# A change to a kernel

A Trainium2 kernel in raw Bass. Each change is traced through the code before it is run; then its result is given, and at the end why.

## The inputs

From the reference program:

~~~python
D_MODEL = 1024
BATCH = 1
SEQ = 256
DEPTH = 2
GRID_W = 64
CTX_LEN = 256
HEAD_DIM = 64
MIX_WIDTH = D_MODEL
N_MIX_HEADS = MIX_WIDTH // HEAD_DIM
N_DIR = 2
RET_HEADS = N_MIX_HEADS // 4
RET_WIDTH = RET_HEADS * HEAD_DIM
RET_CHUNK = 128
GDN_HEADS = N_MIX_HEADS // 4
GDN_WIDTH = GDN_HEADS * HEAD_DIM
GDN_CHUNK = 64
GDN_CONV = 5
SWA_HEADS = N_MIX_HEADS - RET_HEADS - GDN_HEADS
SWA_KV_HEADS = SWA_HEADS // 4
SWA_GROUP = SWA_HEADS // SWA_KV_HEADS
SWA_WIDTH = SWA_HEADS * HEAD_DIM
SWA_KV_WIDTH = SWA_KV_HEADS * HEAD_DIM
WINDOW = 128
ATTN_BLOCK = 128
ROPE_BASE = 10000.0
RET_COLS = 4 * RET_WIDTH
GDN_COLS = 4 * GDN_WIDTH + 2 * N_DIR * GDN_HEADS
SWA_COLS = SWA_WIDTH + 2 * SWA_KV_WIDTH
IN_COLS = RET_COLS + GDN_COLS + SWA_COLS
DENSE_FF = 2816
N_EXPERTS = 8
TOP_K = 2
EXPERT_FF = 3584
MOE_BLOCK = 128
N_DENSE_LAYERS = (DEPTH + 1) // 2
N_MOE_LAYERS = DEPTH // 2
EPS = 1e-6
kernel_name = 'hybrid_retention_deltanet_swa_moe_dit'
~~~

The reference program's inputs, by name, type and shape:

~~~text
x: float32 [1, 256, 1024]
c: float32 [1, 1024]
ctx: float32 [1, 256, 1024]
c_ctx: float32 [1024]
ada_w: float32 [2, 1024, 6144]
ada_b: float32 [2, 6144]
norm1_g: float32 [2, 1024]
w_in: float32 [2, 1024, 2832]
ret_decay: float32 [2, 2, 4]
ret_gn_g: float32 [2, 256]
gdn_conv_w: float32 [2, 5, 768]
gdn_a_log: float32 [2, 2, 4]
gdn_dt_bias: float32 [2, 2, 4]
gdn_norm_g: float32 [2, 64]
swa_sink: float32 [2, 8]
w_out: float32 [2, 1024, 1024]
norm2_g: float32 [2, 1024]
ffn_w1: float32 [1, 1024, 2816]
ffn_w3: float32 [1, 1024, 2816]
ffn_w2: float32 [1, 2816, 1024]
router_w: float32 [1, 1024, 8]
moe_w1: float32 [1, 8, 1024, 3584]
moe_w3: float32 [1, 8, 1024, 3584]
moe_w2: float32 [1, 8, 3584, 1024]
final_g: float32 [1024]
~~~

## The kernel

This version passes the check below. Parts that the changes do not touch are left out, as marked.

~~~python
from contextlib import ExitStack
import numpy as np
import concourse.bass as bass
from concourse import mybir
F32 = mybir.dt.float32
I32 = mybir.dt.int32
ALU = mybir.AluOpType
ACT = mybir.ActivationFunctionType
AX_X = mybir.AxisListType.X
P = 128
D = 1024
DT = D // P
# ... lines 13 to 27 left out
SPILL = 5
# ... lines 29 to 119 left out
    def mark(self, name, key, n=1):
        self.count[name] = self.count.get(name, 0) + n
        assert (name, key) not in self.at, (name, key)
        self.at[name, key] = self.count[name]
        return self.sem(name), n
    def when(self, name, key):
        if self.known is None:
            return self.sem(name), 1
        return self.sem(name), self.known.at[name, key]
# ... lines 129 to 133 left out
def build(nc, A, out, ctab, known):
    ctx = ExitStack()
    with ctx:
        L = Ledger(nc, ctx, known)
        mark, when = L.mark, L.when
        def sb(name, n, dt=F32):
            return ctx.enter_context(nc.sbuf_tensor(name, [P, n], dt))
# ... lines 141 to 157 left out
        psum = [ctx.enter_context(nc.psum_tensor(f"bank{i}", [P, 512], F32)) for i in range(8)]
# ... lines 159 to 249 left out
        def squares(n):
            if n == 3:
                return work[:, 2 * D:2 * D + DT * TOK].rearrange("p (k n) -> p k n", k=DT)
# ... lines 253 to 309 left out
        osb = work[:, 0:2048]
# ... lines 311 to 328 left out
        spare = table[:, CONST["diff"][0]:CONST["diff"][0] + 2 * D]
        side = (work[:, 0:2 * D], spare)
# ... lines 331 to 338 left out
        def rows_bank(u, q):
            return psum[6 + q if type(u) is int and u == 0 else q]
# ... lines 341 to 343 left out
        def sml(n):
            sm_at[0] += n
            return small[:, sm_at[0] - n:sm_at[0]]
        ab = sml(64)
        spz, spe, spl = sml(32), sml(32), sml(32)
        gl = sml(32)
        beta = sml(32)
        gex = sml(128)
        gcs = sml(32)
        kdf = sml(32)
        bgf = sml(32)
        sdec_at = sm_at[0]
        sdec = sml(32)
        ssq = sml(32)
        mx, nmx, rsm, es, den = (sml(UNITS) for _ in range(5))
        lgt, lsum, l256, ln1, ealog = sml(8), sml(4), sml(8), sml(4), sml(8)
        sink8 = sml(8)
        root, rstd = sml(TT), sml(TT)
        hroot = sml(16).rearrange("p (t i q) -> p t i q", t=TT, i=2)
        assert sm_at[0] <= 616, sm_at
        router = sb("router", 64)[:, :].rearrange("p (k e) -> p k e", k=DT)
        rt = small[:, 0:352]
        rt_at = [0]
        def rts(n):
            rt_at[0] += n
            return rt[:, rt_at[0] - n:rt_at[0]]
        lgts = rts(16).rearrange("p (t e) -> p t e", t=2)
        sel = rts(16).rearrange("p (t e) -> p t e", t=2)
        wexp = rts(16).rearrange("p (t e) -> p t e", t=2)
        less, cmp1, cmp2 = (rts(64).rearrange("p (e f) -> p e f", e=8) for _ in range(3))
        rank, over, nm1, wsum, place, intf = rts(8), rts(8), rts(2), rts(2), rts(24), rts(EXPERTS + SPILL)
        nm4, over2, at2, n_spill, n_spill2 = rts(SPILL), rts(8), rts(8), rts(1), rts(1)
# ... lines 376 to 381 stand in the diff
        gate_rows = table[:, same_at + 512:same_at + 768]
        assert centre_at + 512 <= CONST["eye"][0] and same_at + 768 <= CONST["tri"][0]
        assert GROUPS[PLAN[LAST][0]] == 1 and len(PLAN[LAST][1]) == 1 and GROUPS[PLAN[ROWS_AT][0]] == 1 and len(PLAN[ROWS_AT][1]) == 1
        def x_rows(t, q):
            return xT[:, 2 * (2 * t + q):2 * (2 * t + q) + 2, CTX:TOK]
        power = rt[:, 0:4].rearrange("p (t q) -> p t q", t=2)
        final_root, final_rstd = rt[:, 4:6], rt[:, 6:8]
        states = tmpB[:, 0:256].rearrange("p (d i n) -> p d i n", d=2, i=2)
        decayed = tmpB[:, 256:512].rearrange("p (d i n) -> p d i n", d=2, i=2)
        vnew = tmpA[:, 0:256]
        BOTH = [(t, d) for t in range(TT) for d in range(2)]
        def step_decay(n):
            at = [2 * (4 * d + t) * 2 + 2 * c for d, (t, c) in enumerate(steps(d)[n] for d in range(2))]
            apart = at[1] - at[0]
            x = small[:, sdec_at + at[0]:sdec_at + at[0] + 2 * apart].rearrange("p (d x) -> p d x", d=2)
            return x[:, :, 0:2].unsqueeze(3).broadcast_to([P, 2, 2, HD])
        VEC = [vecT[:, l * P:(l + 1) * P] for l in range(2)]
        modv = [m[:, :].rearrange("p (m v) -> p m v", v=2) for m in mods]
        condv = cond[:, :].rearrange("p (k n) -> p k n", k=DT)
        loads = []
        where = {}
        def load(key, s, pieces):
            loads.append((key, s, pieces))
            where[key] = s
        def wtile(ap, c0, n):
            return ap[:, c0:c0 + n].rearrange("(k p) n -> p k n", p=P)
        def kslot(s, n=512):
            return slot(s)[:, 0:DT * n].rearrange("p (k n) -> p k n", k=DT)
        def first_ada(s):
            return slot(s).rearrange("p (k n) -> p k n", k=4)
        def load_ada(l, n, s):
            load(("ada", l, n), s, [(kslot(s), wtile(A["ada_w"][l], n * 512, 512))])
# ... lines 414 to 454 left out
        (moe_sel_ready, moe_gathered, moe_rows_ready, moe_spread, moe_spread_ready, moe_silu_ready,
         moe_hid_ready, moe_hidT_ready, moe_y_ready, moe_scattered, moe_added, ints_ready,
         out_stored, moe_picks, last_rows_made, last_rows_kept, row_tiles_done) = [
             ctx.enter_context(nc.semaphore(n)) for n in (
# ... lines 459 to 462 left out
        x_scattered = [ctx.enter_context(nc.semaphore(f"x_scattered{t}")) for t in range(2)]
# ... lines 464 to 550 left out
        def up_bank(u, kind, g):
            return psum[1 if groups(u) == 1 and kind == "w3" else g]
# ... lines 553 to 563 left out
        def open_bank(pe, key, b):
# ... lines 565 to 569 left out
            return psum[b]
# ... lines 571 to 579 left out
        def bank(key):
            return psum[L.noted("bank", key, 0)]
# ... lines 582 to 596 left out
            def step(ins):
                n[0] += 1
                ins.then_inc(sem, 1)
            def settle():
                eng.wait_ge(sem, n[0])
            return step, settle
        @block.sync
        def _(sp):
            for t in range(TT):
                src = A["ctx"] if t < 2 else A["x"]
                sp.dma_start(xin[:, t * D:(t + 1) * D], src[0, (t % 2) * P:(t % 2 + 1) * P, :])\
                    .then_inc(*mark("x_in", t, 16))
            held = {}
            for key, s, pieces in loads:
                if key == ("sq", 0):
                    sp.dma_start(table[:, NEARLY:NCONST], ctab[:, NEARLY:NCONST])\
                        .then_inc(*mark("table_in", "all", 16))
                if s in held:
                    sp.wait_ge(*when(*L.noted("released", held[s], ("bank_full0", "-"))))
                if key in SUMS_LEAVE:
                    sp.wait_ge(*when(*L.noted("released", SUMS_LEAVE[key], ("bank_full0", "-"))))
                if key in AFTER_PHASE:
                    sp.wait_ge(phase_done, 4 * AFTER_PHASE[key])
                for i, (dst, src) in enumerate(pieces):
                    sp.dma_start(dst, src).then_inc(
# ... lines 622 to 624 left out
            def expert(u, e):
# ... lines 626 to 631 left out
                for n, (kind, c, b) in order:
                    dst = memory(u, n)
                    if first_item and before_load(u, n) == 0:
                        if n == UNREAD[0]:
                            sp.wait_ge(*full(("u", 1, 3)))
                        elif n == BESIDE[0]:
                            for d in range(2):
                                sp.wait_ge(*when("kd", (1, d, steps(d)[6][0])))
                        elif n == 0:
                            for d in range(2):
                                sp.wait_ge(*full(("go", 1, d, steps(d)[7][0])))
                        s = fixed_place[n][1] % RING // SLOT
                        if n not in BESIDE and s in held:
                            sp.wait_ge(*when(*L.noted("released", held[s], ("bank_full0", "-"))))
                    else:
                        sp.wait_ge(moe_used, before_load(u, n))
                    if kind == "w2":
                        dst = dst.rearrange("p (q n) -> p q n", q=2)
                        row = FIRST_COL[c] + 2 * P * b
                        src = w2[bass.ds(e, 1), row:row + 2 * P, :].rearrange("o (p q) n -> p (o q) n", q=2)
                    else:
                        we = w1e if kind == "w1" else w3e
                        src = we[:, b, FIRST_COL[c]:FIRST_COL[c] + 4 * STRIP[c]]
                    sp.dma_start(dst, src).then_inc(piece_sem(u, n), 16)
            for s in range(2, NSLOT):
                held.pop(s, None)
            UNREAD = (2, 3, 7, 12)
            BESIDE = tuple(n for n in range(len(stream(PLAN[0][1]))) if fixed_place[n][0] is not None and before_load(0, n) == 0)
            assert sorted(2 * SLOT + base for base in (0, 8192, GDIR, GDIR + 8192)) == \
                sorted(fixed_place[n][1] % RING for n in UNREAD)
            for u in range(STATIC):
                if u == 1:
                    sp.wait_ge(ints_ready, 1)
                i = column(u)
                expert(u, sp.value_load(ints[0:1, i:i + 1], min_val=0, max_val=EXPERTS - 1) if i else 0)
            n_over = sp.value_load(ints[0:1, 0:1], min_val=0, max_val=SPILL)
            with sp.Fori(0, SPILL) as o:
                with sp.If(o < n_over):
                    e = sp.value_load(ints[0:1, bass.ds(o + EXPERTS, 1)], min_val=0, max_val=EXPERTS - 1)
                    sp.wait_ge(moe_used, pieces_before(o + STATIC))
# ... lines 672 to 678 stand in the diff
        @block.tensor
        def _(pe):
            rot = [0]
            ada_bank = [None]
            def product(key, banks=range(8)):
                banks = [b for b in banks if b != ada_bank[0]]
                rot[0] += 1
                return open_bank(pe, key, banks[rot[0] % len(banks)])
            def mm(o, w, x, start=True, stop=True):
                return nc.tensor.matmul(o, w, x, start=start, stop=stop)
            def turn(o, x, n=P):
                return nc.tensor.transpose(o, x, ident[0:n, 0:n])
            def keep_busy(n, banks=range(8)):
                banks = [b for b in banks if b != ada_bank[0]]
                b = banks[(rot[0] + 1) % len(banks)]
                if uses[b]:
                    pe.wait_ge(L.sem(f"bank_read{b}"), uses[b])
                for _ in range(n):
                    mm(psum[b][:, 0:256], ident, table[:, 0:256])
            def turn_vectors(l):
                pe.wait_ge(*when(f"vec_in{l}", l))
                o = product(("vec", l))
                turn(o[:, 0:NVEC], vrows[0:NVEC, l * P:(l + 1) * P], NVEC).then_inc(*filled(("vec", l)))
            ada_at = [0]
            def ada_first():
                i = ada_at[0]
                m, half, j = i // 4, i // 2 % 2, 2 * (i // 4) + i % 2
                key, piece = ("ada", 0, 0), ("ada_first", m, half)
                if i == 0:
                    open_bank(pe, key, 5)
                if i % 2 == 0:
                    pe.wait_ge(*weights(piece))
                for c in range(4):
                    ins = mm(psum[5][32 * c:32 * c + 32, :], condv[:, 4 * half + c, 6 - 2 * j:38 - 2 * j],
# ... lines 713 to 719 left out
            def ada(count):
                for _ in range(count):
# ... lines 722 to 733 left out
                    for c in range(4):
                        k = 4 * half + c
                        ins = mm(psum[5][32 * c:32 * c + 32, :], condv[:, k, 6 - 2 * j:38 - 2 * j],
# ... lines 737 to 768 left out
            def norm(n, lo=0):
# ... lines 770 to 779 left out
                pe.wait_ge(*when("inverse_root", n))
# ... lines 781 to 795 left out
            def late_half():
# ... lines 797 to 803 left out
                o, w = psum[L.at["bank", key]], kslot(where[source])
# ... lines 805 to 895 left out
            def window(l):
# ... lines 897 to 918 left out
                def values(j):
# ... lines 920 to 923 left out
                    o = psum[L.at["bank", key]]
# ... lines 925 to 935 left out
                for j in range(len(pairs) + LAG + 1):
                    if l and j == 0:
                        keep_busy(5, banks)
                    if j < len(pairs):
                        scores(j)
                    if l and j == 0:
                        keep_busy(3, banks)
# ... lines 943 to 948 left out
                    if l == 0 and j == LAG:
                        keep_busy(6, banks)
# ... lines 951 to 954 left out
                    if len(pairs) <= j < len(pairs) + (2 if l else 3):
                        if j == len(pairs) + 1 - l:
                            keep_busy(4 if l else 2, range(6))
# ... lines 958 to 960 left out
                    if j == len(pairs):
                        gate_sums(l)
                        if l:
                            keep_busy(3, banks)
# ... lines 965 to 989 left out
            def retention(l):
# ... lines 991 to 1024 left out
                if l == 0:
                    keep_busy(4, range(6))
                    ada(2)
                head_scale("r", l, osq2, range(6))
            def head_scale(which, l, squared, banks):
                tiles = range(needed(l) // P, TT)
                if l or which == "g":
                    keep_busy(2, banks)
# ... lines 1033 to 1041 left out
                if l:
                    keep_busy(1, banks)
                pe.wait_ge(*when("head_inverse", (which, l)))
                for i in range(2):
                    o = product((which + "scale", l, i), banks)
# ... lines 1047 to 1050 left out
                    ins.then_inc(*filled((which + "scale", l, i)))
                if which == "g" and l == 0:
                    out_project_early(1)
            def delta_prepare(l):
# ... lines 1055 to 1068 left out
                for t in range(TT):
                    key = ("qkt", l, t)
                    if l == 0 and t == 0:
                        keep_busy(3, unread)
# ... lines 1073 to 1093 left out
            def out_channel_part(c, ks):
                w = kslot(where["wo", 1, c // 4])
                for k in ks:
                    ins = mm(psum[L.at["bank", ("woe", 1, c)]][:, early_columns(c)], w[:, k, (c % 4) * P:(c % 4 + 1) * P],
# ... lines 1098 to 1113 left out
            def delta(l):
# ... lines 1115 to 1133 left out
                if l:
                    keep_busy(2, R6)
# ... lines 1136 to 1227 left out
                keep_busy(2, R6)
# ... lines 1229 to 1256 left out
                for n in range(8):
# ... lines 1258 to 1276 left out
                    for d, (t, c) in enumerate(at_step):
# ... lines 1278 to 1283 left out
                        for i in range(2):
                            at = i * P + c * CHUNK
                            for p in range(2):
                                hp = slice(p * HD, p * HD + HD)
                                ins = mm(psum[6 + d][hp, at:at + CHUNK], states[hp, d, i, :],
# ... lines 1289 to 1308 left out
                    for i in range(2):
                        for d, (t, c) in enumerate(at_step):
# ... lines 1311 to 1314 left out
                            for p in range(2):
                                h = 2 * i + p
                                ins = mm(psum[6 + d][p * HD:p * HD + HD, at:at + CHUNK],
# ... lines 1318 to 1336 left out
            def out_project(l, lo):
                for i in range(2):
                    pe.wait_ge(*when("mixed", (l, i)))
                for n in range(2):
                    pe.wait_ge(*weights(("wo", l, n)))
                    for c in range(4):
                        m = 4 * n + c
                        if l == 0 and m < EARLY:
                            for k in (2, 3):
                                ins = mm(psum[L.at["bank", ("wo", 0, m)]][:, :], kslot(where["wo", 0, 0])[:, k, m * P:(m + 1) * P], oT[:, k, :], False, k == 3)
# ... lines 1347 to 1396 left out
            def project_by_half():
                pe.wait_ge(*weights(("gqk", 1)))
                w = [kslot(where[name, 1]) for name in ("gqk", "gvz")]
                def channel(c, cols, ks=range(DT)):
                    o = psum[L.at["bank", ("gc", 1, c)]]
# ... lines 1402 to 1415 left out
                spread_root(("rstd", 2), when("inverse_root", 2), (2, 3))
# ... lines 1417 to 1427 left out
            def ffn():
                for half, (f0, f1) in enumerate(FF_PARTS):
                    for f in range(f0, f1, 2):
                        pe.wait_ge(*weights(("up", f)))
                        (a11, a12), (a21, a22) = blocks(f)
                        for w in range(2):
# ... lines 1434 to 1439 left out
                            if u == (0, 0):
# ... lines 1441 to 1445 left out
                                spread_root(("rstd", 1), when("inverse_root", 1), (2, 3))
# ... lines 1447 to 1474 left out
                    for p in range(DT // 2):
# ... lines 1476 to 1482 left out
                        def down(name, a, x, ks=range(n)):
# ... lines 1484 to 1486 left out
                            o = psum[L.at["bank", key]]
# ... lines 1488 to 1524 left out
            for k in range(DT):
                o = product(("x", k))
                for t in range(TT):
                    ins = turn(o[:, t * P:(t + 1) * P], xin[:, t * D + k * P:t * D + (k + 1) * P])
# ... lines 1529 to 1534 left out
            keep_busy(2)
            ada(2)
            keep_busy(1, range(6))
            ada_turn(0, 0)
            keep_busy(4)
# ... lines 1540 to 1549 left out
                delta_prepare(l)
                if l == 0:
                    ada(1)
                phase_enter(2 * l + 1)
                if l == 0:
                    ada_turn(1, 0)
                delta(l)
                delta_finish(l)
                if l == 0:
                    ada_turn(1, 2)
                    assert ada_at[0] == 48
                phase_leave(("gscale", l, 1))
                if l == 0:
                    phase_enter(2)
                ada_bank[0] = None
                out_project(l, needed(l))
                if l == 0:
                    ffn()
            for q in range(2):
                for t in range(2):
                    key = ("row", t, q)
                    o = product(key)
                    for j in range(4):
                        ins = turn(o[:, j * P:(j + 1) * P], xT[:, 4 * q + j, CTX + t * P:CTX + (t + 1) * P])
                    ins.then_inc(*filled(key))
                if q == 0:
                    keep_busy(1)
            pe.wait_ge(*when("router", "chosen"))
            o = product("places")
            mm(o[:, 0:8], const("before"), sel[:, 0, :])
            mm(o[:, 8:16], const("ones"), sel[:, 0, :], True, False)
            mm(o[:, 8:16], const("before"), sel[:, 1, :], False, True).then_inc(*filled("places"))
# ... lines 1582 to 1588 stand in the diff
                for q in range(2):
                    pe.wait_ge(*drained(("row", t, q)))
            def gather(u):
                n = GROUP * groups(u)
                for q in range(2):
                    for j in range(4):
                        for t in range(2):
                            ins = mm(rows_bank(u, q)[:, j * P:j * P + n],
                                     token_row(t, 4 * q + j)[:, 0],
                                     pick[:, t * P:t * P + n], t == 0, t == 1)
                    ins.then_inc(moe_gathered, 1)
            def scatter(u):
                pe.wait_ge(moe_y_ready, u + 1)
                pe.wait_ge(moe_spread_ready, u + 1)
                G = groups(u)
                for g in range(G):
                    for half in range(2):
                        for j in range(4):
                            rows_of = slice(GROUP * j, GROUP * j + GROUP)
                            ins = mm(psum[4 + j][:, half * 256:(half + 1) * 256],
                                     yrow[rows_of, g * 256 + half * P:g * 256 + (half + 1) * P],
                                     spread[rows_of, g * 256:(g + 1) * 256], g == 0 and half == 0, g == G - 1 and half == 1)
                ins.then_inc(moe_scattered, 1)
            def gain_and_gate():
                for q in range(2):
                    for j in range(4):
                        k = 4 * q + j
                        ins = mm(psum[2 + q][:, j * P:(j + 1) * P], VEC[1][:, V_FIN + k:V_FIN + k + 1].to_broadcast([P, P]), ident,
                                 j == 0, j == 3)
                    ins.then_inc(last_rows_made, 1)
                for k in range(DT):
                    j, at = k // 2, k % 2 * P
                    ins = mm(psum[5][GROUP * j:GROUP * (j + 1), at:at + P], modv[1][:, 40 + k, 0:1].to_broadcast([P, GROUP]), ident,
                             k % 2 == 0, k % 2 == 1)
                ins.then_inc(last_rows_made, 1)
            def turn_x():
                for (t, q), b in OUT_BANK.items():
                    if b == 0:
                        pe.wait_ge(moe_hid_ready, multiplied_before(LAST) + 1)
                    for j in range(4):
                        mm(psum[b][:, j * P:(j + 1) * P], xT[:, 4 * q + j, CTX + t * P:CTX + (t + 1) * P], ident, j == 0, False)
            def scatter_rows(u):
# ... lines 1631 to 1637 left out
                if again:
                    for (t, q), b in OUT_BANK.items():
                        mm(psum[b][:, :].rearrange("p (a b) -> p a b", a=2), ident, x_rows(t, q), True, False)
                for g in range(G):
                    for turn_of in range(2):
                        if g or turn_of:
                            pe.wait_ge(row_tiles_done, rounds_before(u) + 4 * (2 * g + turn_of))
                        for (t, q), b in OUT_BANK.items():
# ... lines 1646 to 1648 left out
                            mm(psum[b][:, j % 2 * 256:(j % 2 + 1) * 256],
                               spread[rows_of, g * 256 + t * P:g * 256 + (t + 1) * P],
                               yrow[rows_of, g * 256:(g + 1) * 256], False, last)                                .then_inc(x_scattered[t] if last else row_tiles_done, 1)
            def item(u, deferred):
# ... lines 1653 to 1685 left out
                def down(i, between={}):
                    c = cs[i]
                    last = down_pieces(c) - 1
                    for b in range(last + 1):
# ... lines 1690 to 1693 left out
                        for q, g in by_group if b == 0 else sorted(by_group):
                            if (b, q) == (0, 0):
                                pe.wait_ge(moe_hidT_ready, done0 + (i * G + g + 1))
                            for s in range(4):
                                ins = mm(psum[6 + g // 2][GROUP * s:GROUP * (s + 1), g % 2 * 256:(g % 2 + 1) * 256],
# ... lines 1699 to 1703 left out
                        if is_static(u) and u == LAST and last - 4 <= b < last:
                            for _ in range(3 if b < last - 1 else 2):
                                mm(psum[1][:, 0:256], ident, table[:, 0:256])
                def turn_spread():
# ... lines 1708 to 1710 left out
                    for x in range(2 * G):
                        g, t = divmod(x, 2)
                        ins = turn(psum[4 + x // 4][:, x % 4 * P:(x % 4 + 1) * P],
# ... lines 1714 to 1746 left out
            n_over = pe.value_load(ints[0:1, 0:1], min_val=0, max_val=SPILL)
            with pe.Fori(0, SPILL) as o:
                with pe.If(o < n_over):
# ... lines 1750 to 1755 left out
        def _(act):
            step, settle = stepper(act, "act_step")
            def fn(o, i, f, **kw):
                return nc.scalar.activation(o, i, f, **kw)
# ... lines 1760 to 1780 left out
            for k in range(1, DT, 2):
                act.wait_ge(*full(("x", k)))
                fn(xT[:, k, :], bank(("x", k))[:, :], ACT.Copy).then_inc(*read(("x", k)))
# ... lines 1784 to 1797 left out
            def ada_rows(l, g):
# ... lines 1799 to 1801 left out
                fn(arow[:, :], bank(("ada", l, g))[:, :], ACT.Copy).then_inc(*read(("ada", l, g)))
            def norm(n, lo=0):
# ... lines 1804 to 1813 left out
                fn(root[:, lo // P:TT], bank(("ss", n))[:, lo // P:TT], ACT.Sqrt, bias=eps, scale=1.0 / D)\
# ... lines 1815 to 1821 left out
                if n == 0:
                    for k in range(DT):
                        act.wait_ge(*when("normed", (n, k)))
                        fn(hT[:, k, 0:CTX], hT[:, k, 0:CTX], ACT.Identity, bias=mod[:, k, 1:2],
                           scale=mod[:, DT + k, 1:2]).then_inc(*mark("mod_ctx", (n, k)))
                    return
                for k in range(DT):
                    act.wait_ge(*when("normed", (n, k)))
                    if lo == 0:
                        step(fn(hT[:, k, 0:CTX], hT[:, k, 0:CTX], ACT.Identity,
                                bias=mod[:, k, 1:2], scale=mod[:, DT + k, 1:2]))
                    fn(hT[:, k, CTX:TOK], hT[:, k, CTX:TOK], ACT.Identity, bias=mod[:, k, 0:1],
                       scale=mod[:, DT + k, 0:1]).then_inc(*mark("mod", (n, k)))
            def norm_by_half():
# ... lines 1836 to 1843 left out
                def modulate(k, cols, s, name, at):
                    fn(hT[:, k, cols], hT[:, k, cols], ACT.Identity, bias=mod[:, k, s:s + 1],
                       scale=mod[:, DT + k, s:s + 1]).then_inc(*mark(name, at))
# ... lines 1847 to 1852 left out
                fn(root[:, 0:2], bank(("ss_ctx", 1))[:, 0:2], ACT.Sqrt, bias=eps, scale=1.0 / D).then_inc(*read(("ss_ctx", 1)))
# ... lines 1854 to 1863 left out
                fn(first[0], bank(key)[:, 0:CTX], ACT.Copy).then_inc(*read(key))
                key = ("ss", 1)
                act.wait_ge(*full(key))
                fn(root[:, 2:4], bank(key)[:, 2:4], ACT.Sqrt, bias=eps, scale=1.0 / D).then_inc(*read(key))
# ... lines 1868 to 1872 left out
                fn(first[1], bank(key)[:, 0:CTX], ACT.Copy).then_inc(*read(key))
            def norm_after_ffn():
# ... lines 1875 to 1880 left out
                def modulate(k, cols, s, ready, name):
                    act.wait_ge(*ready)
                    fn(hT[:, k, cols], hT[:, k, cols], ACT.Identity, bias=mod[:, k, s:s + 1],
                       scale=mod[:, DT + k, s:s + 1]).then_inc(*mark(name, (2, k)))
# ... lines 1885 to 1888 left out
                fn(root[:, 0:2], bank(key)[:, 0:2], ACT.Sqrt, bias=eps, scale=1.0 / D).then_inc(*read(key))
# ... lines 1890 to 1896 left out
                fn(root[:, 2:4], bank(key)[:, 2:4], ACT.Sqrt, bias=eps, scale=1.0 / D).then_inc(*read(key))
                for k in range(DT):
                    modulate(k, lat_cols, 0, when("normed", (2, k)), "mod")
            def first_products(lo, hi):
                for i in range(lo, hi):
# ... lines 1902 to 1906 left out
                    fn(in_first[i % 2], bank(key)[:, 0:CTX], ACT.Copy).then_inc(*read(key))
            def project(l):
# ... lines 1909 to 1911 left out
                for c in range(6 if l else 0):
# ... lines 1913 to 1915 left out
                    fn(cin[:, c, s0:2, 2:258], bank(key)[:, s0 * CTX:TOK].rearrange("p (s n) -> p s n", n=CTX),
                       ACT.Copy).then_inc(*read(key))
# ... lines 1918 to 1936 left out
                step(fn(spe, spe, ACT.Exp, scale=-1.0))
                for d in range(2):
                    step(fn(beta[:, 16 * d:16 * d + 16].rearrange("p (t h) -> p t h", t=TT),
                            ab.rearrange("p (t c) -> p t c", t=TT)[:, :, 8 + 4 * d:12 + 4 * d], ACT.Exp, scale=-1.0))
# ... lines 1941 to 1943 left out
            def decays(l, h):
# ... lines 1945 to 1947 left out
                step(fn(m[:, 0:512], const("diff"), ACT.Exp, scale=lgt[:, h:h + 1], bias=l256[:, h:h + 1]))
                fn(growth(h), const("diff"), ACT.Exp, scale=ln1[:, h:h + 1], bias=l256[:, 4 + h:5 + h])\
                    .then_inc(*mark("decays_exp", (l, h)))
            def window(l):
                pairs = window_pairs(l)
                def turned(j):
                    nk = CTX if pairs[j][1] < 2 else TOK
                    for p in range(2):
                        key = ("pt", l, j, p)
                        act.wait_ge(*full(key))
                        fn(pT(j, p)[:, 0:nk], bank(key)[:, 0:nk], ACT.Copy).then_inc(*read(key))
                def out_tile(m):
# ... lines 1960 to 1963 left out
                    if l:
                        fn(oT[:, 3 + m:5 + m, CTX:TOK], bank(key)[:, :].rearrange("p (c n) -> p c n", c=2), ACT.Copy)\
                            .then_inc(*read(key))
                    else:
                        fn(oT[:, 4 + m, :], bank(key)[:, :], ACT.Copy).then_inc(*read(key))
                for j in range(len(pairs) + LAG + 2):
# ... lines 1970 to 1974 left out
                    if j < len(pairs):
# ... lines 1976 to 1978 left out
                        for p in range(2):
# ... lines 1980 to 1983 left out
                            fn(prob(i, nk), bank(("sc", l, j, p))[:, 0:nk], ACT.Exp, scale=SCALE, bias=nmx[:, one_col],
# ... lines 1985 to 1998 left out
            def retention(l):
# ... lines 2000 to 2008 left out
                for i in range(2):
                    key = ("ro", l, i)
                    act.wait_ge(*full(key))
                    fn(oraw2[i][:, lo:TOK], bank(key)[:, lo:TOK], ACT.Copy).then_inc(*read(key))
# ... lines 2013 to 2025 left out
            def delta_prepare(l):
                for t in range(TT):
# ... lines 2028 to 2032 left out
                    fn(tok[:, t, 0:512], bank(key)[:, :], ACT.Copy).then_inc(*read(key))
                act.wait_ge(*when("squares_summed", (l, 3)))
                fn(ssq, ssq, ACT.Sqrt, bias=eps).then_inc(*mark("qk_square", (l, "root")))
                for t in range(TT):
                    key = ("qkt", l, t)
                    act.wait_ge(*full(key))
                    fn(qkT[:, :, t * P:(t + 1) * P], bank(key)[:, :].rearrange("p (c n) -> p c n", c=4), ACT.Copy)\
                        .then_inc(*read(key))
            def delta(l):
                def copy_out(key, dst, n=512):
                    act.wait_ge(*full(key))
                    fn(dst, bank(key)[:, 0:n], ACT.Copy).then_inc(*read(key))
                for t, d in BOTH:
                    key = ("kq", l, d, t)
                    act.wait_ge(*full(key))
                    fn(gKQ(d, t), bank(key)[:, :].rearrange("p (x n) -> p x n", x=2), ACT.Copy).then_inc(*read(key))
# ... lines 2049 to 2052 left out
                def right_sides(t, d):
                    for h in range(4):
                        at, hs = 16 * d + 4 * t + h, slice(h * HD, h * HD + HD)
                        step(fn(grp(gRW[d], t, 256)[:, hs], tok[:, t, 256 + h * HD:256 + h * HD + HD], ACT.Copy,
                                scale=bgf[:, at:at + 1]))
                        ins = fn(grp(gRU[d], t, 256)[:, hs], tok[:, t, 512 + h * HD:512 + h * HD + HD], ACT.Copy,
                                 scale=beta[:, at:at + 1])
# ... lines 2060 to 2065 left out
                for p in range(2):
# ... lines 2067 to 2069 left out
                    fn(gCrossed(p), bank(key)[:, :].rearrange("p (t x) -> p t x", t=2), ACT.Copy).then_inc(*read(key))
                def first_sums(half, p):
# ... lines 2072 to 2074 left out
                    fn(gS(half, p), bank(key)[:, :], ACT.Copy).then_inc(*read(key))
# ... lines 2076 to 2099 left out
            def ffn():
                for half, (f0, f1) in enumerate(FF_PARTS):
                    for f in range(f0, f1, 2):
                        for w in range(2):
                            u = (f, w)
                            if f:
                                act.wait_ge(*full(("h1", u)))
                                act.wait_ge(*drained(("h2", (f - 2, w)) if f > f0 else ("y6", (0, 2 + w))))
                                fn(first[w], bank(("h1", u))[:, 0:CTX], ACT.Copy).then_inc(*read(("h1", u)))
# ... lines 2109 to 2113 left out
                    for p in range(DT // 2):
                        key = ("y1", (half, p))
                        if (half, p) != (1, DT // 2 - 1):
                            act.wait_ge(*full(key))
                            act.wait_ge(*drained(("y6", (half, p - 2)) if p >= 2 else ("h6", (f1 - 2, p))))
                            fn(first[p % 2], bank(key)[:, 0:CTX], ACT.Copy).then_inc(*read(key))
# ... lines 2120 to 2123 left out
            def phase_leave():
                step(fn(one[:, 0:1], eps, ACT.Copy))
# ... lines 2126 to 2154 left out
            act.wait_ge(*when("inverse_root", 3))
            for q in range(2):
                for t in range(2):
                    key = ("row", t, q)
                    act.wait_ge(*full(key))
                    fn(token_row(t, 4 * q, 4), bank(key)[:, :].rearrange("p (k n) -> p k n", k=4), ACT.Copy, scale=rstd[:, 2 + t:3 + t])\
# ... lines 2161 to 2166 left out
            fn(one[:, 0:1], eps, ACT.Copy).then_inc(*mark("route_exp", 0))
            def rows_out(u):
                n = GROUP * groups(u)
                for q in range(2):
                    act.wait_ge(moe_gathered, rows_taken(u) * 2 + (q + 1))
                    for j in range(4):
                        k = 4 * q + j
                        ins = fn(item_rows(u)[:, k, 0:n], rows_bank(u, q)[:, j * P:j * P + n], ACT.Identity,
                                 bias=modv[1][:, 24 + k, 0:1], scale=modv[1][:, 32 + k, 0:1])
                    ins.then_inc(moe_rows_ready, 1)
            def item(u):
                G, cs, done0 = groups(u), chunks_of(u), multiplied_before(u)
                def silu(i):
                    n = STRIP[cs[i]]
                    if i or not (type(u) is int and u == 0):
                        act.wait_ge(moe_hidT_ready, done0 + i * G)
                    for g in range(G):
                        wait_up(act, u, "w1", i, g)
                        fn(hid[:, g * STRIP[0]:g * STRIP[0] + n], up_bank(u, "w1", g)[:, 0:n], ACT.Silu).then_inc(moe_silu_ready, 1)
                def spread_out():
                    act.wait_ge(moe_spread, u + 1)
                    for at in range(0, G * 256, 512):
                        to = min(G * 256, at + 512)
                        ins = fn(spread[:, at:to], psum[4 + at // 512][:, 0:to - at], ACT.Copy)
                    ins.then_inc(moe_spread_ready, 1)
                for i in range(len(cs)):
                    silu(i)
                spread_out()
                if type(u) is int and u == ROWS_AT:
                    for i, (to, bank_of, n) in enumerate(((gain_rows[0], 2, 512), (gain_rows[1], 3, 512), (gate_rows, 5, 256))):
                        act.wait_ge(last_rows_made, i + 1)
                        fn(to, psum[bank_of][:, 0:n], ACT.Copy).then_inc(last_rows_kept, 1)
                if is_static(u) and u + 1 in OWN:
                    rows_out(u + 1)
            rows_out(0)
            for u in range(STATIC):
                item(u)
            act.wait_ge(ints_ready, 1)
            n_over = act.value_load(ints[0:1, 0:1], min_val=0, max_val=SPILL)
            with act.Fori(0, SPILL) as o:
                with act.If(o < n_over):
                    rows_out(o + STATIC)
                    item(o + STATIC)
            preload_sqrt()
# ... lines 2211 to 2216 stand in the diff
                act.wait_ge(*when("mean_square", t))
                fn(final_root[:, t:t + 1], final_root[:, t:t + 1], ACT.Sqrt, bias=eps, scale=1.0 / D)\
                    .then_inc(*mark("final_root", t))
            square_row(0, 0)
            square_row(0, 1)
            square_row(1, 0)
# ... lines 2223 to 2228 stand in the diff
            step, settle = stepper(dve, "dve_step")
            def halves(lo):
                return ([(slice(0, CTX), 1)] if lo == 0 else []) + [(slice(CTX, TOK), 0)]
            v.memset(cond[:, :], 0.0).then_inc(*mark("cond_zero", 0))
            def vectors(l):
                dve.wait_ge(*full(("vec", l)))
                v.tensor_copy(VEC[l][:, 0:NVEC], bank(("vec", l))[:, 0:NVEC]).then_inc(*read(("vec", l)))
            for k in range(0, DT, 2):
                dve.wait_ge(*full(("x", k)))
                v.tensor_copy(xT[:, k, :], bank(("x", k))[:, :]).then_inc(*read(("x", k)))
            vectors(0)
            def ada(l, g):
                key = ("adaT", l, g)
                dve.wait_ge(*full(key))
                dve.wait_ge(*drained(("vec", l)))
                ms = slice(16 * g, 16 * g + 16)
                v.tensor_tensor(modv[l][:, ms, :].rearrange("p (j c) v -> p j c v", j=4),
                                bank(key)[:, 0:32].rearrange("p (c j v) -> p j c v", c=4, j=4),
                                VEC[l][:, ms].rearrange("p (j c) -> p j c", j=4).unsqueeze(3)
                                .broadcast_to([P, 4, 4, 2]), ALU.add).then_inc(*read(key))
                dve.wait_ge(*drained(key))
                if g != 1:
                    w = g // 2
                    m = modv[l][:, 24 * w + 8:24 * w + 16, :]
                    gain = VEC[l][:, V_N2 if w else V_N1:][:, 0:8].unsqueeze(2).broadcast_to([P, 8, 2])
                    v.scalar_tensor_tensor(out=m, in0=m, scalar=1.0, in1=gain, op0=ALU.add, op1=ALU.mult)\
                        .then_inc(*mark("scales", (l, w)))
            def add_squares(n, k, lo=0):
                dve.wait_ge(*when("square", (n, k)))
                if k > 1:
                    dve.wait_ge(*when("squares_added", (n, k - 1)))
                a = squares(n)[:, 0, lo:TOK]
# ... lines 2261 to 2274 left out
            def norm(n, lo=0):
# ... lines 2276 to 2280 left out
                v.reciprocal(rstd[:, lo // P:TT], root[:, lo // P:TT]).then_inc(*mark("inverse_root", n))
# ... lines 2282 to 2392 left out
            def project(l):
# ... lines 2394 to 2438 left out
                step(v.reciprocal(beta, beta))
# ... lines 2440 to 2461 left out
            def window(l):
# ... lines 2463 to 2487 left out
                def normalize(j):
# ... lines 2489 to 2492 left out
                    v.reciprocal(den[:, cols], den[:, cols]).then_inc(*mark("divisor", (l, j)))
# ... lines 2494 to 2561 left out
            def head_inverse(which, l, base, name):
# ... lines 2563 to 2565 left out
                v.reciprocal(hroot[:, t0:TT], hroot[:, t0:TT]).then_inc(*mark("head_inverse", (which, l)))
                for i in range(2):
                    if which == "r":
                        dve.wait_ge(*drained(("rmean", l, i)))
                    key = (which + "scale", l, i)
# ... lines 2571 to 2573 left out
                for i in range(2):
                    dve.wait_ge(*when(name, (l, i)))
                    dve.sem_inc(*read((which + "scale", l, i)))
            def delta_prepare(l):
# ... lines 2578 to 2586 left out
                step(v.reciprocal(ssq, ssq))
# ... lines 2588 to 2753 left out
            def norm_by_half():
# ... lines 2755 to 2768 left out
                v.reciprocal(rstd[:, 0:2], root[:, 0:2]).then_inc(*mark("root_ctx", 1))
# ... lines 2770 to 2782 left out
                v.reciprocal(rstd[:, 2:4], root[:, 2:4]).then_inc(*mark("inverse_root", 1))
# ... lines 2784 to 2932 left out
            def norm_after_ffn():
# ... lines 2934 to 2941 left out
                v.reciprocal(rstd[:, 0:2], root[:, 0:2]).then_inc(*mark("root_ctx", 2))
# ... lines 2943 to 2956 left out
                v.reciprocal(rstd[:, 2:4], root[:, 2:4]).then_inc(*mark("inverse_root", 2))
# ... lines 2958 to 3026 left out
            v.reciprocal(rstd[:, 2:TT], root[:, 2:TT]).then_inc(*mark("inverse_root", 3))
            dve.wait_ge(*full("logits"))
            dve.wait_ge(*drained("bias"))
            dve.wait_ge(*when("inverse_root", 3))
# ... lines 3031 to 3107 left out
            step(v.reciprocal(wsum, wsum))
# ... lines 3109 to 3174 left out
            def add_rows(u):
# ... lines 3176 to 3178 left out
                for k in range(DT):
                    ins = v.scalar_tensor_tensor(out=xT[:, k, CTX:TOK], in0=psum[4 + k // 2][:, k % 2 * LAT:(k % 2 + 1) * LAT],
# ... lines 3181 to 3184 left out
            def item(u, deferred):
# ... lines 3186 to 3206 left out
                    add_rows(u - 1)
                if len(cs) == 1:
                    next_picks()
                multiply(0)
                if len(cs) == 2:
                    next_picks()
                for i in range(1, len(cs)):
                    multiply(i)
                if not is_static(u) or u == LAST:
                    return
                dve.wait_ge(moe_used, pieces_before(u) + len(stream(cs)))
                for at in range(0, G * 256, 512):
                    to = min(G * 256, at + 512)
                    ins = v.tensor_copy(yrow[:, at:to], psum[6 + at // 512][:, 0:to - at])
                ins.then_inc(moe_y_ready, 1)
            for u in range(STATIC):
                item(u, u > 0)
            def gated_rows(overs):
                dve.wait_ge(moe_used, overs * NPIECE + FIXED)
                v.tensor_tensor(yrow[:, 0:256], psum[6][:, 0:256], gate_rows, ALU.mult).then_inc(moe_y_ready, 1)
                v.tensor_tensor(yrow[:, 256:512], psum[6][:, 256:512], gate_rows, ALU.mult)
                v.tensor_tensor(yrow[:, 512:1024].rearrange("p (g n) -> p g n", g=2), psum[7][:, :].rearrange("p (g n) -> p g n", g=2),
                                gate_rows.unsqueeze(1).broadcast_to([P, 2, 256]), ALU.mult).then_inc(moe_y_ready, 1)
            n_over = dve.value_load(ints[0:1, 0:1], min_val=0, max_val=SPILL)
            dve.wait_ge(last_rows_kept, 3)
            with dve.Fori(0, SPILL) as o:
                with dve.If(o < n_over):
                    gated_rows(o)
                    for t in range(2):
                        dve.wait_ge(x_scattered[t], o * 2 + 2)
                    for (t, q), b in OUT_BANK.items():
                        ins = v.tensor_copy(x_rows(t, q), psum[b][:, :].rearrange("p (a b) -> p a b", a=2))
# ... lines 3239 to 3257 stand in the diff
            step, settle = stepper(pool, "pool_step")
            def conv(l):
                pool.wait_ge(*(when("down_done", (1, DT // 2 - 1)) if l else full(("ss", 0))))
                if l:
                    step(g.memset(cin[:, 0:2, 0, :], 0.0))
                    settle()
                step(g.memset(cin[:, :, :, 0:2], 0.0))
                g.memset(cin[:, :, :, 258:260], 0.0).then_inc(*mark("pads", l))
                pool.wait_ge(*drained(("vec", l)))
                pool.wait_ge(*when("pads", l))
                for c in range(5 if l else 6):
                    if l:
                        pool.wait_ge(*drained(("gc", l, c)))
                    else:
                        pair_done(pool, c // 2)
                    for k in range(5):
                        w = VEC[l][:, V_CONV + 6 * k + c:V_CONV + 6 * k + c + 1]
                        x = cin[:, c, :, k:k + 256]
                        tap = taps[:, (k % 2) * 512:(k % 2) * 512 + 512].rearrange("p (s n) -> p s n", s=2)
                        if k == 0:
                            step(g.tensor_scalar(acc[:, c], x, w, None, ALU.mult))
                            continue
                        step(g.tensor_scalar(tap, x, w, None, ALU.mult))
                        settle()
                        ins = g.tensor_tensor(acc[:, c], acc[:, c], tap, ALU.add)
                        if k < 4:
                            step(ins)
                    ins.then_inc(*mark("conv", (l, c)))
            def window(l):
                for j, (m, t) in enumerate(window_pairs(l)):
                    pool.wait_ge(*when("divisor", (l, j)))
                    for p in range(2):
# ... lines 3290 to 3352 left out
def kernel(**inputs):
# ... lines 3354 to 3360 left out
    for _ in range(2):
# ... lines 3362 to 3365 left out
        out = nc.dram_tensor("out_0_dram", (1, LAT, D), _mybir.dt.float32, kind="ExternalOutput").ap()
# ... lines 3367 to 3369 left out
~~~

## The check

Each version is built for the chip and then run in the instruction-level simulator with its race detector on. The run must end, and the outputs must be finite and agree with the reference within bounds. A version can fail by a data race, a semaphore race, a deadlock, NaN or inf, wrong values, a read of memory that it has not written, or a refusal by the build. The simulator fills memory that was never written with NaN and refuses most reads of bytes that still belong to an earlier tile.

## Change 1, to the kernel above

~~~diff
--- before.py
+++ after.py
@@ -376,6 +376,8 @@
         itemf = small[:, 352:352 + 6 * (ITEMS + 1)]
         items = itemf.rearrange("p (i u) -> p i u", i=6)
         poolone = sb("poolone", 1)
+        def out_part(t, q):
+            return osb[:, t * D + q * 512:t * D + (q + 1) * 512]
         OUT_BANK = {(0, 0): 2, (0, 1): 3, (1, 0): 5, (1, 1): 0}
         same_at, centre_at = CONST["same"][0], CONST["centre"][0]
         gain_rows = (table[:, same_at:same_at + 512], table[:, centre_at:centre_at + 512])
@@ -672,7 +674,7 @@
                     expert(o + STATIC, e)
             for t in range(2):
                 for q in range(2):
-                    sp.wait_ge(*when("out_row", (t, q)))
+                    sp.wait_ge(*when("last_out_row" if (t, q) == (1, 1) else "out_row", (t, q)))
                     at = t * D + q * 512
                     sp.dma_start(out[0, t * P:(t + 1) * P, q * 512:(q + 1) * 512], osb[:, at:at + 512]).then_inc(out_stored, 16)
             sp.wait_ge(out_stored, 64)
@@ -1582,7 +1584,7 @@
             o = product("counts")
             mm(o[:, 0:8], const("ones"), sel[:, 0, :], True, False)
             mm(o[:, 0:8], const("ones"), sel[:, 1, :], False, True).then_inc(*filled("counts"))
-            keep_busy(3)
+            keep_busy(1)
             for b in range(8):
                 pe.wait_ge(L.sem(f"bank_read{b}"), uses[b])
             for t in range(2):
@@ -2211,6 +2213,8 @@
             def square_row(t, q):
                 if q == 0:
                     act.wait_ge(x_scattered[t], n_over * 2 + 2)
+                else:
+                    act.wait_ge(*when("gained", (t, q)))
                 fn(gates[:, (2 * t + q) * 512:(2 * t + q + 1) * 512], psum[OUT_BANK[t, q]][:, :], ACT.Square,
                    accum_out=power[:, t, q:q + 1]).then_inc(*mark("power", (t, q)))
             def root_row(t):
@@ -2223,6 +2227,9 @@
             root_row(0)
             square_row(1, 1)
             root_row(1)
+            act.wait_ge(*when("final_inverse", 1))
+            act.wait_ge(*when("gained", (1, 1)))
+            fn(out_part(1, 1), out_part(1, 1), ACT.Copy, scale=final_rstd[:, 1:2]).then_inc(*mark("last_out_row", (1, 1)))
         @block.vector
         def _(dve):
             v = nc.vector
@@ -3239,19 +3246,36 @@
                     ins.then_inc(moe_added, 1)
                     item(o + STATIC, False)
             gated_rows(n_over)
-            for t in range(2):
+            def gained(t, q):
+                if q:
+                    dve.wait_ge(x_scattered[t], n_over * 2 + 2)
+                else:
+                    dve.wait_ge(*when("power", (t, q)))
+                v.tensor_tensor(out_part(t, q), psum[OUT_BANK[t, q]][:, :], gain_rows[q], ALU.mult).then_inc(*mark("gained", (t, q)))
+            def mean_square(t):
                 for q in range(2):
                     dve.wait_ge(*when("power", (t, q)))
                 v.tensor_tensor(final_root[:, t:t + 1], power[:, t, 0:1], power[:, t, 1:2], ALU.add)\
                     .then_inc(*mark("mean_square", t))
-            for t in range(2):
+            def inverse_root(t):
                 dve.wait_ge(*when("final_root", t))
-                step(v.reciprocal(final_rstd[:, t:t + 1], final_root[:, t:t + 1]))
-                settle()
-                for q in range(2):
-                    v.scalar_tensor_tensor(out=osb[:, t * D + q * 512:t * D + (q + 1) * 512], in0=psum[OUT_BANK[t, q]][:, :],
-                                           scalar=final_rstd[:, t:t + 1], in1=gain_rows[q],
-                                           op0=ALU.mult, op1=ALU.mult).then_inc(*mark("out_row", (t, q)))
+                v.reciprocal(final_rstd[:, t:t + 1], final_root[:, t:t + 1]).then_inc(*mark("final_inverse", t))
+            def out_row(t, q):
+                dve.wait_ge(*when("final_inverse", t))
+                dve.wait_ge(*when("gained", (t, q)))
+                v.tensor_scalar(out_part(t, q), out_part(t, q), final_rstd[:, t:t + 1], None, ALU.mult)\
+                    .then_inc(*mark("out_row", (t, q)))
+            gained(0, 1)
+            gained(0, 0)
+            gained(1, 1)
+            mean_square(0)
+            gained(1, 0)
+            inverse_root(0)
+            out_row(0, 0)
+            mean_square(1)
+            out_row(0, 1)
+            inverse_root(1)
+            out_row(1, 0)
         @block.gpsimd
         def _(pool):
             g = nc.gpsimd
~~~

### Trace

1. The diff, hunk by hunk.
- Hunk 1: adds `out_part(t, q)`, a 512-column view of `osb` at `t * D + q * 512`.
- Hunk 2: SP waits on `last_out_row` for piece (1,1) and on `out_row` for the other three.
- Hunk 3: `keep_busy(3)` becomes `keep_busy(1)` after the "counts" product.
- Hunk 4: ACT `square_row(t, 1)` now waits for `gained`.
- Hunk 5: ACT scales piece (1,1) in place with `final_rstd[:, 1:2]` and marks `last_out_row`.
- Hunk 6: the DVE tail is split into `gained`, `mean_square`, `inverse_root` and `out_row`. It touches banks 2, 3, 5 and 0, `osb`, `power`, `final_root` and `final_rstd`.

2. Slices. `out_part` gives (0,0) 0:512, (0,1) 512:1024, (1,0) 1024:1536 and (1,1) 1536:2048. `osb = work[:, 0:2048]` covers all four. SP computes `at = t * D + q * 512`, the same numbers, and `osb` is bound before the function is defined.

3. The `keep_busy` hunk. Each call writes garbage through `mm(psum[b][:, 0:256], ident, table[:, 0:256])` after `pe.wait_ge(L.sem(f"bank_read{b}"), uses[b])`. Going from three matmuls to one removes two writes that carry no increment. `rot` is not advanced by `keep_busy`, so later bank choices stay put, and the loop over all eight `bank_read` semaphores still follows.

4. Mark values. The ledger's cumulative counts must match the increment order.
- `gained`, all on DVE: (0,1)=1, (0,0)=2, (1,1)=3, (1,0)=4.
- `power`, all on ACT: (0,0)=1, (0,1)=2, (1,0)=3, (1,1)=4.
- `final_inverse`: 1, 2. `mean_square`: 1, 2. `final_root`: 1, 2.
- `out_row`, all on DVE: (0,0)=1, (0,1)=2, (1,0)=3. `last_out_row`: 1, on ACT.

SP waits for 1, 2 and 3 on `out_row`, then 1 on `last_out_row`. No name has two engines as producers, and (1,1) of `out_row` is neither marked nor asked for. The ScalarE and VectorE queues are strict FIFO by the Trainium skill's PSUM page, so value k means the k-th marked instruction.

5. Could the crossed waits deadlock? Walking the two queues:
- DVE `gained(0,1)` needs only `x_scattered[0]`; ACT square (0,0) needs the same.
- DVE `gained(0,0)` needs power 1, already issued. ACT square (0,1) needs gained 1, already issued.
- DVE `gained(1,1)` needs `x_scattered[1]`; ACT square (1,0) needs the same.
- `mean_square(0)` needs power 2; ACT `root_row(0)` needs mean_square 1.
- `gained(1,0)` needs power 3, and that square precedes `root_row(0)`.
- `inverse_root(0)` needs final_root 1, then `out_row(0,0)` follows.
- ACT square (1,1) needs gained 3; `mean_square(1)` needs power 4.
- `out_row(0,1)`, then ACT `root_row(1)`, `inverse_root(1)`, `out_row(1,0)`; ACT's final copy needs final_inverse 2 and gained 3.

Every wait refers to something earlier in a combined order, so there is no cycle.

6. Do ACT and DVE meet in one PSUM bank? Even two reads collide on a bank and quadrant.
- Bank 2 (0,0): ACT reads, then DVE waits `when("power", (0, 0))`.
- Bank 3 (0,1): DVE reads, then ACT waits `when("gained", (0, 1))`.
- Bank 5 (1,0): ACT first, DVE behind power 3.
- Bank 0 (1,1): DVE first, ACT behind gained 3.

Each shared bank has a wait between its two readers. While DVE is on bank 3 ACT is on bank 2, which is a different bank.

7. Is PE finished with those banks? `x_scattered[t]` gets one increment per q from the `last` matmul, so 2 per item, and `n_over * 2 + 2` is the final total. With n_over = 0 the wait is for 2, with n_over = 5 for 12. For t = 0 that covers banks 2 and 3 while PE may still write banks 5 and 0. `gained(1,1)` has its own wait on `x_scattered[1]`. `gained(t, 0)` relies on power (t,0), whose ACT instruction waited for the same total. All PE banks are closed.

8. Memory under `osb`, now written earlier. Formerly the first DVE write followed `final_root` 0, hence ACT square (1,0), hence `x_scattered[1]`. Now `gained(0,1)` starts at `x_scattered[0]`, while PE still reads `spread` and `yrow` for t = 1. Does `work[:, 0:2048]` hold anything live then? `side[0]` is the same range, and it may take weight pieces. `gated_rows(n_over)` first waits `moe_used >= overs * NPIECE + FIXED`, the count for all pieces, so weight loads and their readers are done. The definitions of `yrow` and `spread` are left out; no printed line puts them in `work`.

9. Another overlap question: ACT square (0,0) writes `gates[:, 0:512]` while DVE writes `osb[:, 512:1024]`. The squares use `(2t+q)*512` and `osb` uses `t*D+q*512`, the same offset. Even if both names were one buffer, DVE would overwrite (0,1), and ACT's later junk square output would spoil it. The definition of `gates` is left out, and nothing printed aliases it to `work`. This stays open without evidence against it.

10. Same-engine hazards on DVE. `out_row` reads what `gained` wrote and the scalar that `inverse_root` wrote. The VectorE page of the Trainium skill warns that the pipeline flush does not make such a read safe. Here `dve.wait_ge(*when("final_inverse", t))` and `dve.wait_ge(*when("gained", (t, q)))` close both, replacing the removed `settle()`. `mean_square` waits on both power values. ACT's in-place copy also waits for both inputs.

11. Operand legality. `gained` takes one PSUM input and one SBUF input, so the limit of one PSUM tensor holds. The `tensor_scalar` is fp32, SBUF to SBUF, exactly in place: source and destination coincide, so the two-port split reads each element at its own address. The form with `None, ALU.mult` already appears in `conv`. ACT Copy with a `[P, 1]` scale is already used in `right_sides`.

12. Values. Formerly (x * rstd) * gain; now (x * gain) * rstd, which differs by fp32 rounding only. `gain_rows` is guarded by `dve.wait_ge(last_rows_kept, 3)`. Squares read PSUM and not the gained rows, so the mean is unchanged.

13. SP's store of (1,1) follows the ACT copy, and the other stores follow their `out_row`. After an `out_row`, nothing writes that slice again. Three new semaphores join the ledger; the total cannot be formed from the printed lines.

14. Weighing. No certain fault appears. The riskiest new access is the early `osb` write by `gained(0,1)`: its weight-piece part is closed by `dve.wait_ge(moe_used, overs * NPIECE + FIXED)`, while `gates`, `yrow` and `spread` rest on unseen placements. The bank pairs are closed by the power and gained waits. The forecast is a pass, with a data race on an aliased buffer as the main alternative.

Verdict before the run: it passes the check (chance of passing: 80 in 100).

### Result

The version passed the check. It also gave the right result on a Trainium2 chip.

## Why change 1 passed

A near version failed with a semaphore race:

~~~text
SemaphoreRace: SP (I-2098) waits for semaphore $161 out_row >= 3, which can be met by Activation (I-16780) (incremented it to 3) and also by DVE (I-20675) (incremented it to 4): on hardware the wait may pass after either.
~~~

From that version to this one:

~~~diff
--- before.py
+++ after.py
@@ -675,5 +675,5 @@
             for t in range(2):
                 for q in range(2):
-                    sp.wait_ge(*when("out_row", (t, q)))
+                    sp.wait_ge(*when("last_out_row" if (t, q) == (1, 1) else "out_row", (t, q)))
                     at = t * D + q * 512
                     sp.dma_start(out[0, t * P:(t + 1) * P, q * 512:(q + 1) * 512], osb[:, at:at + 512]).then_inc(out_stored, 16)
@@ -2230,5 +2230,5 @@
             act.wait_ge(*when("final_inverse", 1))
             act.wait_ge(*when("gained", (1, 1)))
-            fn(out_part(1, 1), out_part(1, 1), ACT.Copy, scale=final_rstd[:, 1:2]).then_inc(*mark("out_row", (1, 1)))
+            fn(out_part(1, 1), out_part(1, 1), ACT.Copy, scale=final_rstd[:, 1:2]).then_inc(*mark("last_out_row", (1, 1)))
         @block.vector
         def _(dve):
~~~

The place most easily broken is the handoff of the four stored pieces to SP. The change splits their last writers over two engines: DVE writes (0,0), (0,1) and (1,0), and ACT scales (1,1) in place. The line that keeps it right is `mark("last_out_row", (1, 1))` on ACT, matched by SP's `when("last_out_row" if (t, q) == (1, 1) else "out_row", (t, q))`.

With it, `out_row` has one producer, DVE, whose three increments come in queue order, and SP's waits for 1, 2 and 3 each have one meaning.

The near version let ACT increment `out_row` too. `mark` numbers increments in trace order, so ACT's (1,1), traced in the scalar block, took 1, and DVE's pieces took 2, 3 and 4. The message shows the result: SP's wait for `out_row >= 3` could be met by Activation or by DVE. ACT's copy needs `final_inverse` for t=1 and `gained` (1,1), yet nothing orders it against DVE's `out_row(1, 0)`, issued after that inverse. The rule, for increments of 1 as here, is that an increment which a wait does not count must be ordered after that wait or after the increments it counted.

Bank sharing holds through the crossed `power` and `gained` waits.

The trace in hindsight. The forecast was right. Step 4 decided it: `out_row` gets 1, 2, 3 from DVE alone and `last_out_row` gets 1 from ACT, so "No name has two engines as producers" is exactly what the near version broke. Step 6 closes the four bank pairs, step 5 the crossed waits, step 10 the same-engine reads. Steps 8, 9 and 13 rested on left-out lines: where `gates`, `yrow` and `spread` lie, and the semaphore total. The passing check settles for the simulator that these raise no race and that the build accepts the total; the chip run gave the right result. Step 14 ranked the early `osb` write as riskiest, while the near run's fault lay in the shared `out_row` count.

To carry over. When a change moves one of several counted writes to another engine, check that each semaphore waited on by intermediate value still has a single producer, with its increments on compute instructions, or that each increment a wait does not count is ordered after that wait or after the increments it counted, and that the waiter asks for the new name.
